# A change to a kernel

A Trainium2 kernel in Tile. Each change is traced through the code before it is run; then its result is given, and at the end why.

## The inputs

From the reference program:

~~~python
D_MODEL = 2048
BATCH = 1
SEQ = 256
DEPTH = 1
GRID_W = 64
CTX_LEN = 256
HEAD_DIM = 128
NA_HEADS = 4
DN_HEADS = 4
FT_GROUPS = 4
SG_GROUPS = 4
N_BRANCH = 4
W_NA = NA_HEADS * HEAD_DIM
W_DN = DN_HEADS * HEAD_DIM
W_FT = FT_GROUPS * HEAD_DIM
W_SG = SG_GROUPS * HEAD_DIM
W_BR = W_NA
NA_WIN_R = 8
NA_WIN_C = 16
DN_CHUNK = 64
DN_CONV = 5
SG_CHUNK = 128
D_FF = ((8 * D_MODEL + 3 * 256 - 1) // (3 * 256)) * 256
N_MOD = 6
IN_SPLITS = (W_NA, W_NA, W_NA, 3 * W_DN, W_DN, 2 * DN_HEADS, 2 * DN_HEADS, W_FT, W_SG, W_SG)
D_IN = sum(IN_SPLITS)
EPS = 1e-6
NEG_INF = -1e30
kernel_name = "hybrid_dit_natten_deltanet_fnet_gmlp"
_drawn_inputs = setup_inputs
def setup_inputs(seed: int = 0) -> dict:
    key = jax.random.key(seed)
    ks = iter(jax.random.split(key, 40))
    f32 = jnp.float32
    def nrm(shape, scale):
        return jax.random.normal(next(ks), shape, f32) * scale
    def gain(shape):
        return 1.0 + nrm(shape, 0.02)
    dt = jnp.exp(jax.random.uniform(next(ks), (DEPTH, 2, DN_HEADS), f32, math.log(1e-3), math.log(1e-1)))
    return {
        "x": nrm((BATCH, SEQ, D_MODEL), 1.0),
        "c": nrm((BATCH, D_MODEL), 1.0),
        "ctx": nrm((BATCH, CTX_LEN, D_MODEL), 1.0),
        "c_ctx": nrm((D_MODEL,), 1.0),
        "w_ada": nrm((DEPTH, D_MODEL, N_MOD * D_MODEL), 0.5 * D_MODEL ** -0.5),
        "b_ada": nrm((DEPTH, N_MOD * D_MODEL), 0.02),
        "norm1_w": gain((DEPTH, D_MODEL)),
        "norm2_w": gain((DEPTH, D_MODEL)),
        "w_in": nrm((DEPTH, D_MODEL, D_IN), D_MODEL ** -0.5),
        "na_qnorm": gain((DEPTH, HEAD_DIM)),
        "na_knorm": gain((DEPTH, HEAD_DIM)),
        "na_rpb": nrm((DEPTH, NA_HEADS, 2 * NA_WIN_R - 1, 2 * NA_WIN_C - 1), 0.5),
        "dn_conv": nrm((DEPTH, DN_CONV, 3 * W_DN), DN_CONV ** -0.5),
        "dn_a_log": jnp.log(jax.random.uniform(next(ks), (DEPTH, 2, DN_HEADS), f32, 1.0, 16.0)),
        "dn_dt_bias": dt + jnp.log(-jnp.expm1(-dt)),
        "dn_onorm": gain((DEPTH, HEAD_DIM)),
        "sg_w": nrm((DEPTH, SG_GROUPS, SG_CHUNK, SG_CHUNK), SG_CHUNK ** -0.5),
        "sg_b": nrm((DEPTH, SG_GROUPS, SG_CHUNK), 0.02),
        "sg_vnorm": gain((DEPTH, W_SG)),
        "w_gate": nrm((DEPTH, N_BRANCH, D_MODEL, D_MODEL), D_MODEL ** -0.5),
        "b_gate": nrm((DEPTH, N_BRANCH, D_MODEL), 0.02),
        "w_branch": nrm((DEPTH, N_BRANCH, W_BR, D_MODEL), W_BR ** -0.5),
        "w_out": nrm((DEPTH, D_MODEL, D_MODEL), D_MODEL ** -0.5),
        "ffn_w1": nrm((DEPTH, D_MODEL, D_FF), D_MODEL ** -0.5),
        "ffn_w3": nrm((DEPTH, D_MODEL, D_FF), D_MODEL ** -0.5),
        "ffn_w2": nrm((DEPTH, D_FF, D_MODEL), D_FF ** -0.5),
    }
def setup_inputs(seed=0):
    import zlib
    import numpy as np
    out = dict(_drawn_inputs(seed))
    spreads = {}
    factors = {'norm1_w': 8.0,
     'norm2_w': 8.0,
     'na_qnorm': 8.0,
     'na_knorm': 8.0,
     'na_rpb': 8.0,
     'dn_onorm': 8.0,
     'sg_b': 8.0,
     'sg_vnorm': 8.0,
     'b_gate': 8.0}
    for name, (base, spread) in spreads.items():
        noise = np.random.default_rng([zlib.crc32(name.encode()), seed]).standard_normal(out[name].shape)
        drawn = base * np.exp(spread * noise) if base else spread * noise
        out[name] = jnp.asarray(drawn.astype(out[name].dtype))
    for name, factor in factors.items():
        out[name] = (out[name] * factor).astype(out[name].dtype)
    return out
~~~

## The kernel

This version passes the check below. Parts that the changes do not touch are left out, as marked.

~~~python
from contextlib import ExitStack
import numpy as np
import concourse.bacc as bacc
import concourse.bass as bass
import concourse.tile as tile
from concourse import mybir
from concourse.bass_utils import run_bass_kernel_spmd
F32 = mybir.dt.float32
F32R = mybir.dt.float32r
BF16 = mybir.dt.bfloat16
AF = mybir.ActivationFunctionType
ALU = mybir.AluOpType
# ... lines 13 to 15 left out
P = 128
D = 2048
T = 256
KT = D // P
NH = 4
DH = 128
DFF = 5632
NF = DFF // 512
EPS = 1e-6
NEG = -1e30
ISD = DH ** -0.5
C_BADA, C_N1, C_N2, C_CONV, C_QN, C_KN = 0, 96, 112, 128, 188, 189
NCOLS = 190
# ... lines 29 to 35 stand in the diff
def _ada_on_pe(t):
    return t in PE_ADA
class Event:
    def __init__(self):
        self.t = None
class Issue:
    def __init__(self):
        self.tune(CFG.get("hopA", CFG["hop"]), CFG.get("winA", CFG["win"]), CFG.get("hoppA", CFG["hopp"]), CFG.get("winA0", 3.0))
        self.now = 0.0
        self.clk = {"V": 0.0, "A": 0.0, "G": 0.0}
        self.table = None
# ... lines 47 to 52 stand in the diff
        self.count += 1
        lane = [prio, self.count, gen, self.now, None, None]
        self.lanes.append(lane)
        self.lanes.sort(key=lambda l: l[:2])
        self._step(lane)
    def _step(self, lane):
        lane[4] = next(lane[2], None)
        if lane[4] is None:
            self.lanes.remove(lane)
    def _turn(self, lane):
        what, arg = lane[4][:2]
        if what == "wait":
            if arg.t is None:
                return False
            lane[3] = max(lane[3], arg.t)
        elif what == "poll":
            if not arg():
                return False
            lane[3] = max(lane[3], self.now)
        elif what == "set":
            arg.t = lane[3] + (self.HOP if lane[5] else 0.0)
        elif what == "delay":
            lane[3] += arg
        elif what == "P":
            if lane[3] + ((self.HOP if lane[0] < 4 else self.hopp) if lane[5] else 0.0) > self.now:
                return False
            self.now += arg
            lane[3] = self.now
        else:
            window = self.win0 if lane[0] < 4 else self.win
            ready = lane[3] + ((self.HOP if lane[0] < 4 else CFG["hopb"]) if lane[5] not in (None, what) else 0.0)
            if ready > self.now + CFG["eps"] or self.clk[what] > self.now + window:
                return False
            cost = arg
            if what == "A" and len(lane[4]) > 2 and lane[4][2] != self.table:
                self.table = lane[4][2]
                cost += 1.3
            self.clk[what] = max(self.clk[what], ready) + cost
            lane[3] = self.clk[what]
        if what in ("P", "V", "A", "G"):
            lane[5] = what
        elif what != "set":
            lane[5] = None
        self._step(lane)
        return True
    def pump(self):
        moved = True
        while moved:
            moved = False
            for lane in list(self.lanes):
# ... lines 103 to 110 stand in the diff
                if ev.t is not None:
                    break
                self.now += 0.1
                self.pump()
            assert ev.t is not None
            while self.now < ev.t:
                self.now = min(ev.t, self.now + 0.3)
                self.pump()
    def drain(self):
        for _ in range(100000):
            if not self.lanes:
                return
            self.now += 0.1
            self.pump()
        raise AssertionError
def build(ctx, tc, A, dbg=None):
    nc = tc.nc
    V, S, G, PE = nc.vector, nc.scalar, nc.gpsimd, nc.tensor
    def out_dbg(name, ap):
        if dbg is not None and name in dbg:
            nc.gpsimd.dma_start(dbg[name], ap)
    def pool(name, bufs=1, **kw):
        return tc.tile_pool(name=name, bufs=bufs, **kw)
    cp = ctx.enter_context(pool("const"))
    rawp = ctx.enter_context(pool("raw", 3))
    hip = ctx.enter_context(pool("hi", 3))
    lop = ctx.enter_context(pool("lo", 3))
    sp = ctx.enter_context(pool("small", 2))
    pacc = ctx.enter_context(pool("pacc", 4, space=PSUM))
    dram = ctx.enter_context(pool("dram", 1, space=DRAM))
    def acc_tile():
        return pacc.tile([P, 512], F32, name="acc")
    cols = cp.tile([P, NCOLS], F32, name="cols")
    mats = cp.tile([P, NMATS], F32, name="mats")
    ident = mats[:, M_ID:M_ID + P]
# ... lines 146 to 148 left out
    mod = cp.tile([P, 96], F32, name="mod")
    V.memset(mod, 0.0)
    epsc = gpar[:, 16:17]
    V.memset(epsc, EPS)
    def mean_rsqrt(out, in_, scale):
        S.activation(out, in_, AF.Sqrt, bias=epsc, scale=scale)
        V.reciprocal(out, out)
    hp = ctx.enter_context(pool("h"))
    s1 = ExitStack()
    y8 = s1.enter_context(pool("y8", 4))
    cb = hp.tile([P, D], F32, name="cb")
    hH = hp.tile([P, KT, T], F32R, name="hH")
    hL = hp.tile([P, KT, T], F32R, name="hL")
    kdn = hp.tile([P, 4, 512], F32, name="kdn")
    vdn = hp.tile([P, 4, 512], F32, name="vdn")
    ab = hp.tile([P, 4, 16], F32, name="ab")
    hp.tile([P, 32], F32, name="gap")
    kna = y8.tile([P, 4, 512], F32, name="kna", tag="y8")
    vna = y8.tile([P, 4, 512], F32, name="vna", tag="y8")
    first_inst = len(nc.cur_bb.bb.instructions)
    iq = Issue()
    bank = [ctx.enter_context(pool(f"ps{i}", space=PSUM)) for i in range(4)]
    def ps_bank(i):
        return bank[i].tile([P, 512], F32, name="ps")
    def pin():
        last = {}
        for inst in list(nc.cur_bb.bb.instructions)[first_inst:]:
            if inst.engine in last:
# ... lines 177 to 186 stand in the diff
    def queue(srcs, n_ada=0):
        for j, src in enumerate(srcs):
            plan.append(("w", src, 4))
            for _ in range(n_ada * (j + 1) // len(srcs) - n_ada * j // len(srcs)):
                if ada_rest:
                    plan.append(("ada", ada_rest.pop(0), 4))
    ada_of = [[u * 16 + kt for kt in range(k0, k0 + gn) for u in (0, 1)] for k0, gn in GROUPS] + [list(range(32, 32 + ATAIL))]
    w_of = [[("w8", W_IN[b, k0 // 4][:, k0 % 4:k0 % 4 + gn], gn) for b in range(4)] for k0, gn in GROUPS]
    for item in CFG.get("start", "a0 x0 x1 s0 s1 a16 w0 a1 a17 x2 x3 w1 w2 w3 s2 s3 s4").split():
        n = int(item[1:])
        plan.append(w_of[0][n] if item[0] == "w" else ({"a": "ada", "x": "x", "s": "s"}[item[0]], n, 0 if item[0] == "s" else 4))
    n_start = len(plan)
    plan += [("ada", t, 4) for t in ada_of[0] if ("ada", t, 4) not in plan[:24]]
    for gi in range(len(GROUPS)):
        n = len(ada_of[gi + 1])
        for b in range(4):
            if gi:
                plan.append(w_of[gi][b])
            plan += [("ada", t, 4) for t in ada_of[gi + 1][n * b // 4:n * (b + 1) // 4] if ("ada", t, 4) not in plan[:24]]
    PROJ = (7, 5, 6, 4)
    GATES = (3, 2, 0)
    for b in PROJ:
        queue([W_IN[b, g] for g in range(4)], CFG["nproj"])
    for n, i in enumerate(GATES):
# ... lines 211 to 213 left out
        queue(srcs, CFG["ngate"][n])
    queue([W_IN[9, g] for g in range(4)], CFG["nz"])
    queue([w for c in range(4) for w in [W_GATE[1, c, g] for g in range(4)] + [W_BR[1, c]]], CFG["ndn"])
    queue([A["w_out"][c, g] for c in range(3) for g in range(4)], CFG["nout"])
    queue([A["w_out"][3, g] for g in range(4)])
    assert len(ada_rest) <= 16
    for f in range(NF):
        queue([A[w][f, g] for w in ("w1", "w3") for g in range(4)], 2 if f else 0)
    assert not ada_rest
    queue([A["w2"][c, f] for c in range(4) for f in range(NF)])
    n_half = sum(n // 2 for kind, _, n in plan if kind in ("w", "w8"))
    raws = {}
    arrived, used = [Event() for _ in plan], [Event() for _ in plan]
    split_done, mm_done = [Event() for _ in range(n_half)], [Event() for _ in range(n_half)]
    ada_done, ada_lat = {t: Event() for t in range(96)}, {t: Event() for t in range(32)}
    cT_done, cb_done, ccb_done = Event(), Event(), Event()
    halves, pa_free = [], [Event()]
    pa_free[0].t = 0.0
# ... lines 232 to 263 stand in the diff
        yield "wait", arrived[e]
        raw = raws.pop(e).rearrange("p k c -> p (k c)")
        if _ada_on_pe(t):
            w3 = raw.rearrange("p (k c) -> p k c", k=KT)
            yield "wait", cT_done
            before, own = pa_free[-1], Event()
            pa_free.append(own)
            yield "wait", before
# ... lines 272 to 283 stand in the diff
            yield "V", 0.1
            V.tensor_copy(modA[:, :, t], pa[:, P:P + 2])
            yield "set", own
            yield "set", ada_lat[t]
        elif t < 32:
            yield "wait", cb_done
            yield "V", cv(D)
# ... lines 291 to 298 stand in the diff
        else:
            limit = max(iq.now, arrived[e].t) + CFG.get('slack', 1)
            yield "poll", lambda: len(halves) - state["k"] >= 2 or iq.now >= limit
            yield "V", cv(D)
            V.scalar_tensor_tensor(raw, raw, 1.0, cb, ALU.mult, ALU.mult, accum_out=mod[:, t:t + 1])
# ... lines 304 to 312 stand in the diff
                if k in late:
                    for ev in late[k][0]:
                        yield "wait", ev
                    both = late[k][1]()
                    hi, lo = both[:, 0], both[:, 1]
                else:
                    if len(ring["half"]) >= 3:
                        yield "wait", mm_done[ring["half"][-3]]
                    ring["half"].append(k)
                    hi = hip.tile([P, 2, 512], F32R, name="whi")
                    lo = lop.tile([P, 2, 512], F32R, name="wlo")
                yield "A", ca(1024)
                S.copy(hi, raws[e][:, 2 * q:2 * q + 2])
                yield "V", cv(1024)
                V.tensor_tensor(lo, raws[e][:, 2 * q:2 * q + 2], hi.bitcast(F32), ALU.subtract)
                halves.append((hi, lo))
                yield "set", split_done[k]
                k += 1
            del raws[e]
            yield "set", used[e]
    accs_free = []
    def acc_pair():
        res = []
        for _ in range(2):
            if len(accs_free) >= 4:
                iq.stall(accs_free[-4])
            accs_free.append(Event())
            res.append((acc_tile(), accs_free[-1]))
        return [r[0] for r in res], [r[1] for r in res]
    def half_block(accs, xs, kt0, start, stop, seeded=False):
# ... lines 343 to 345 left out
        hi, lo = halves[k]
        for acc, (xh, xl, off) in zip(accs, xs):
# ... lines 348 to 353 left out
        mm_done[k].t = iq.now
    def half_blocks(accs, xs, kts, n0, ready, done, cut=1):
        k0 = state["k"]
        state["k"] += len(kts)
        for a, acc in enumerate(accs):
            for c in range(cut if a else 1):
                cs = slice(512 // cut * c, 512 // cut * (c + 1)) if a else slice(0, 512)
                for n, kt0 in enumerate(kts):
                    iq.stall(split_done[k0 + n], *ready[n][a])
                    hi, lo = halves[k0 + n]
                    xh, xl, off = xs[n][a]
# ... lines 365 to 370 left out
                    if a == len(accs) - 1 and c == cut - 1:
                        mm_done[k0 + n].t = iq.now
                if done:
                    done[a + c].t = iq.now + iq.HOP
    def blocks(accs, xs, n, seeded=False):
# ... lines 376 to 378 left out
        done.t = iq.now + iq.HOP
        return done
    lat = [(hH, hL, 0), (hH, hL, P)]
    proj_done = {}
    def project(b, outt, following=None):
        accs, free = acc_pair()
# ... lines 385 to 387 left out
        blocks(accs, lat, 4)
        def evac():
            for tt in range(2):
                yield "A", ca(512)
                S.copy(outt[:, tt], accs[tt])
                yield "set", free[tt]
            yield "set", done
        iq.add(evac(), 1)
    sa = ExitStack()
# ... lines 397 to 409 stand in the diff
    wab4 = ap1.tile([P, 32 * (KT + 3)], F32R, name="wabr")
    wabr = wab4.rearrange("p (k c) -> p k c", c=32)
    G.memset(wab4[:, 32 * KT:].bitcast(F32), 0.0)
    xg = [xp.tile([P, D], F32, name="xt") for _ in range(4)]
# ... lines 414 to 420 stand in the diff
    hc = {}
# ... lines 422 to 483 stand in the diff
        yield "V", 0.35
# ... lines 485 to 502 stand in the diff
            if s_ and gi not in hc:
                if gi > 1:
                    yield "wait", group_done[gi - 2]
# ... lines 506 to 519 stand in the diff
            yield "A", ca(n)
            S.copy(oh, hs)
            yield "V", cv(n)
            V.tensor_tensor(ol, hs, oh.bitcast(F32), ALU.subtract)
            for u in us:
                yield "set", h_done[s_][kt][u]
    accA, accA_free = {}, []
    evac_done = {}
    def seed_lane(gi, b, tt, slot):
        if slot >= 4:
            yield "wait", accA_free[slot - 4]
        acc = acc_tile()
        if gi:
            yield "wait", evac_done[gi - 1, b, tt]
            yield "A", ca(512)
            S.copy(acc, acc_sb[b][:, tt])
        accA[gi, b, tt] = acc
        yield "set", seeded[gi, b, tt]
    def evac_lane(gi, b, tt, done, slot):
        yield "wait", done
        yield "A", ca(512)
# ... lines 541 to 560 stand in the diff
    order[0] += [(b, 0, tt, j) for bs, tts in (((2,), (0, 1)), ((0, 1, 2), (2,)), ((0, 1, 2), (3,)), ((3,), range(4)))
                 for b in bs for tt in tts for j in range(2)]
    seq_ab = [(gi, b, tt) for gi in range(len(GROUPS)) for b, q, tt, j in order[gi] if q == j == 0]
# ... lines 564 to 573 stand in the diff
        pt = ps_bank(3)
        for tt in range(4):
            PE.transpose(pt[:, 32 * tt:32 * tt + 32], abT[:, P * tt:P * tt + P], ident[0:32, 0:32])
        pt = pt[:, 0:P].rearrange("p (t c) -> p t c", t=4)
        yield "A", 0.2
        S.copy(ab, pt[:, :, 0:16])
# ... lines 580 to 591 stand in the diff
            acc = accA[gi, b, tt]
            xh, xl = (hH[:, kt], hL[:, kt]) if s_ == 0 else (hc[gi][0][:, kt - k0], hc[gi][1][:, kt - k0])
# ... lines 594 to 607 stand in the diff
                        for xx in (hH[:, kt], hL[:, kt]) if s_ == 0 else (hc[gi][0][:, kt - k0], hc[gi][1][:, kt - k0]):
                            PE.matmul(abp[:, T * s_:T * s_ + T], wab4[:, 32 * kt:32 * kt + P], xx, start=n_ab == 0,
                                      stop=kt == KT - 1, skip_group_check=True)
                            n_ab += 1
                    iq.pe(0.22 * gn)
                if gi == len(GROUPS) - 1:
                    iq.add(ab_lane(), 1)
        group_done[gi].t = iq.now
    iq.stall(ab_done, *(evac_done[len(GROUPS) - 1, b, tt] for b in range(4) for tt in range(4)))
    if CFG.get('onlyA'):
        iq.lanes = []
        sa.close()
# ... lines 620 to 625 stand in the diff
    dsm = sc.enter_context(pool("dsm"))
    dsm.tile([P, 24], F32, name="gap")
    mgp = sc.enter_context(pool("mg"))
    gq = sc.enter_context(pool("gq", 2))
    mg0 = mgp.tile([P, 2, 2, 512], F32, name="mg0")
    sb = ExitStack()
    bp = sb.enter_context(pool("bp"))
    def pr_tile(name):
        return bp.tile([P, 2, 512], F32, name=name, tag="pr", bufs=3)
    def y_split(yh, yl, src, n):
        yield "A", ca(n)
        S.copy(yh, src)
        yield "V", cv(n)
        V.tensor_tensor(yl, src, yh.bitcast(F32), ALU.subtract)
    def rsqrt_steps(out, in_, scale):
        yield "A", 0.2, "sqrt"
        S.activation(out, in_, AF.Sqrt, bias=epsc, scale=scale)
        yield "V", 0.1
        V.reciprocal(out, out)
    decays_done, k_done, kt_done, qt_done = (Event() for _ in range(4))
# ... lines 646 to 655 left out
        tiles, b = room
# ... lines 657 to 662 left out
        for tt in range(2 * ns):
# ... lines 664 to 666 left out
        out = tiles("cv")[:, 0:2 * T].rearrange("p (s t) -> p s t", s=2)[:, 0:ns]
# ... lines 668 to 694 left out
        S.activation(gg, gg, AF.Exp, scale=-1.0)
        S.activation(eal, gpar[:, 0:8], AF.Exp)
        yield "A", 0.2, "ln"
        S.activation(gg, gg, AF.Ln, bias=one)
# ... lines 699 to 730 left out
    def k_lane():
        yield from conv_back(kdn, 1, (lambda n: bp.tile([P, 2 * (T + 4)], F32, name=n), 0))
        for tt in range(4):
# ... lines 734 to 739 left out
        for tt in range(4):
# ... lines 741 to 746 left out
    def na_norm(src, n, dst, wc, x, done):
# ... lines 748 to 750 left out
        for tt in range(n):
# ... lines 752 to 758 left out
        for tt in range(n):
            s4 = src[:, tt].rearrange("p (h d) -> p h d", h=NH)
# ... lines 761 to 767 left out
            S.activation(dst[:, :, P * tt:P * tt + P], tp.rearrange("p (h t) -> p h t", h=NH), AF.Copy,
                         scale=cols[:, wc:wc + 1])
# ... lines 770 to 774 left out
    def na_lane(qna, qt):
# ... lines 776 to 781 left out
        for h in range(NH):
            bias = bp.tile([P, T], F32, name=f"bias{qt}")
# ... lines 784 to 816 left out
            ts_ = slice(P * qt, P * qt + P)
# ... lines 818 to 823 left out
        for tt in range(2):
# ... lines 825 to 870 left out
        for tt in range(2):
# ... lines 872 to 899 left out
    def dn_stage(dp):
# ... lines 901 to 910 left out
        ev = {n: Event() for n in ("kt0", "kt1", "kt2", "kt3", "bm0", "bm1", "q", "qv", "y", "scan0", "scan1")}
# ... lines 912 to 920 left out
        def qv_lane():
            room = (lambda n: dp.tile([P, 2 * (T + 4)], F32, name=n, tag={"pad": "l20", "cv": "l21"}[n]), 1)
            for t in range(4):
                yield "wait", ev[f"kt{t}"]
# ... lines 925 to 942 left out
        def bm_lane(x):
            for t in range(4):
                yield "wait", ev[f"kt{t}"]
            for tt in ((2, 3), (0, 1))[x]:
# ... lines 947 to 957 left out
                for d in range(2):
# ... lines 959 to 970 left out
                    for b in range(4):
                        ps_ = slice(32 * b, 32 * b + 32)
                        src = Bm[d][tt][ps_, :, 32 * b:32 * b + 32]
# ... lines 974 to 1082 left out
        def scan_lane(d):
            yield "wait", ev["y"]
            yield "wait", ev["qv"]
# ... lines 1086 to 1183 left out
    def request_gate(key):
        gate_waits[key] = accs_free[-4:-2]
# ... lines 1186 to 1188 left out
    def bias_lane():
        for n, key in enumerate(GATE_SEQ):
# ... lines 1191 to 1196 left out
            yield "wait", gate_wanted[key]
            for ev in gate_waits[key]:
# ... lines 1199 to 1204 left out
    def gate_lane(i, cbk, ga, gfree, st, prev):
        first = i == GATES[0]
        yield "wait", prev
        if first and cbk == 2:
            yield "wait", na_done
            merged.append(y8.tile([P, 2, 2, 512], F32, name="mg1", tag="y8"))
# ... lines 1211 to 1213 left out
        for tt in range(2):
# ... lines 1215 to 1219 left out
        for tt in range(2):
# ... lines 1221 to 1247 left out
    def row_lane(dst, rows, m0, done):
        for t in range(m0, m0 + 16):
            if t in ada_done:
                yield "wait", ada_done[t]
# ... lines 1252 to 1270 left out
    dn = {}
    dn_open = Event()
    def dn_start():
        for ev in na_half:
            yield "wait", ev
        yield "set", na_done
        for ev in (k_done, decays_done, yst_done, yft_done):
# ... lines 1278 to 1307 left out
    iq.add(row_lane(g1r, dp.tile([16, P], F32, name="rows", tag="l11"), 32, g1_done), 5)
    x2 = [hp.tile([P, D], F32, name="x2", tag=n) for n in ("kdn", "vdn")]
    for tt in range(2):
# ... lines 1311 to 1315 left out
    def ydn_lane():
# ... lines 1317 to 1323 left out
        for tt in range(2):
# ... lines 1325 to 1335 left out
        for tt in range(2):
# ... lines 1337 to 1344 left out
        for tt in range(2):
# ... lines 1346 to 1351 left out
            ts_ = slice(P * tt, P * tt + P)
# ... lines 1353 to 1383 left out
    a2 = hp.tile([P, KT], F32, name="a2")
# ... lines 1385 to 1390 left out
    def a2_lane():
        for m0 in (48, 64):
            for t in range(m0, m0 + 16):
                if t in ada_done:
                    yield "wait", ada_done[t]
# ... lines 1396 to 1415 left out
    def xn_lane(tt):
# ... lines 1417 to 1422 left out
        for c in range(4):
            if c not in xn:
                xn[c] = t4((P, 2, 512), "xn") if c < 3 else None
            if c > 1:
                yield "wait", h2_done[tt][4 * c - 8 + CFG.get('xw', 0)]
# ... lines 1428 to 1431 left out
    def h2_lane(parts, b):
        for kt, tts in parts:
            for tt in tts:
                yield "wait", xn_done[tt][kt // 4]
            n = P * len(tts)
            ts_ = slice(P * tts[0], P * tts[0] + n)
            yield "P", 0.23 * len(tts)
            hs = ps_bank(b)[:, 0:2 * n].rearrange("p (k t) -> p k t", k=2)
# ... lines 1440 to 1453 left out
    for tt in range(2):
# ... lines 1455 to 1460 left out
    for cbk in range(4):
        accs, free = acc_pair()
        done = [Event(), Event()]
        for tt in range(2):
# ... lines 1465 to 1486 left out
    def ffn_lane(f, a1_, f1, d1, st):
        yield "wait", d1
        us = [ff["uq"].tile([P, 512], F32, name="us") for _ in range(2)]
        for tt in range(2):
# ... lines 1491 to 1495 left out
        for tt in range(2):
# ... lines 1497 to 1499 left out
        for tt in range(2):
# ... lines 1501 to 1504 left out
            ks, ts_ = slice(4 * f, 4 * f + 4), slice(P * tt, P * tt + P)
# ... lines 1506 to 1527 left out
            iq.add(row_lane(g2r, up_.tile([16, P], F32, name="rows"), 80, g2_done), 5)
# ... lines 1529 to 1536 left out
        for c0, ev in zip(range(512 * cbk, 512 * cbk + 512, n), done):
# ... lines 1538 to 1546 left out
    for cbk in range(4):
        accs, free = acc_pair()
        done = [Event() for _ in range(3)]
        for tt in range(2):
# ... lines 1551 to 1567 left out
def _mats():
    i = np.arange(P)
    p, f = i[:, None], i[None, :]
    up, lo = (p <= f), (p >= f)
    parts = [p == f, np.where(up, 0.0, NEG), np.where(lo, 0.0, NEG), p // 32 == f // 32]
# ... lines 1573 to 1582 left out
def _window():
    col = np.arange(64)
    start = np.clip(col - 8, 0, 48)
    win = (col[None, :] >= start[:, None]) & (col[None, :] < start[:, None] + 16)
# ... lines 1587 to 1593 left out
    ca = np.ascontiguousarray
# ... lines 1595 to 1632 left out
    A = {n: nc.dram_tensor(n, a.shape, mybir.dt.from_np(a.dtype), kind="ExternalInput").ap() for n, a in arrays.items()}
# ... lines 1634 to 1640 left out
~~~

## The check

Each version is built for the chip and then run in the instruction-level simulator with its race detector on. The run must end, and the outputs must be finite and agree with the reference within bounds. A version can fail by a data race, a semaphore race, a deadlock, NaN or inf, wrong values, a read of memory that it has not written, or a refusal by the build. The simulator fills memory that was never written with NaN and refuses most reads of bytes that still belong to an earlier tile. Tile gives a tile its slot at its first write; tiles of one tag take their slots in the order in which the code first writes them, while other ready work may be reordered; a deadlock over slots is found when the kernel is built. The race detector takes semaphore waits and drains, with what follows from them, as order. Queue order serves between TensorE's matmuls and transposes, except in the row-tile case below; on another engine it does not order a compute instruction's write after an earlier compute instruction's read, whatever the distance. It also counts as data races, when nothing orders them, two engines on one PSUM bank and 32-partition quadrant, reads included; two matmuls from different row tiles of one tiling mode into one bank and quadrant; and two Pool instructions in which different Q7 cores both read or both write the same 16 partitions, the cores being counted from each operand's start partition. A wait on an engine's compute instruction covers its earlier compute instructions. Most reads of SBUF or PSUM bytes last written under another tensor's name are refused, padding included.

## Change 1, to the kernel above

~~~diff
--- before.py
+++ after.py
@@ -29,7 +29,7 @@
 M_ID, M_EF, M_EB, M_BD = (128 * i for i in range(4))
 NMATS = 512
 AHEAD = 3000
-CFG = {'cvpos': 3, 'cv': 0, 'qv': 0, 'dn': 0, 'ev': 2000, 'evp': 0, 'evx': 0, 'evf': 0, 'evA': 0, 'ahead': 3000, 'adahp': 0, 'proj': {7: 2, 4: 2, 5: 2, 6: 2, 8: 2, 9: 2}, 'gate': {2: 1, 3: 1, 0: 1, 1: 3}, 'wout': [4, 4, 4, 0], 'hopp': 0.2, 'hopb': 0.25, 'hop': 0.2, 'win': 0.5, 'eps': 0.1, 'nz': 1, 'ndn': 11, 'nout': 4, 'groups': [[0, 2], [2, 2], [4, 2], [6, 2], [8, 2], [10, 2], [12, 2], [14, 2]], 'pe': [1, 18], 'pa': 5, 'atail': 8, 'nproj': 2, 'ngate': [9, 0, 8], 'start': 'a0 s0 x0 x1 s1 a16 w0 a1 a17 x2 w1 x3 w2 w3 s2 s3 s4', 'px1': 2, 'psp': 3, 'hoppA': 0.25, 'winA': 0.5, 'winA0': 1, 'hopA': 0.1, 'cw': [0, 0], 'ph1': 1, 'pseed': 0, 'pevac': 1, 'slack': 0.5}
+CFG = {'cfirst': [1, 2, 3], 'step': 0.15, 'cvpos': 3, 'cv': 0, 'qv': 0, 'dn': 0, 'ev': 2000, 'evp': 0, 'evx': 0, 'evf': 0, 'evA': 0, 'ahead': 3000, 'adahp': 0, 'proj': {7: 2, 4: 2, 5: 2, 6: 2, 8: 2, 9: 2}, 'gate': {2: 1, 3: 1, 0: 1, 1: 3}, 'wout': [4, 4, 4, 0], 'hopp': 0.2, 'hopb': 0.25, 'hop': 0.2, 'win': 0.5, 'eps': 0.1, 'nz': 1, 'ndn': 11, 'nout': 4, 'groups': [[0, 2], [2, 2], [4, 4], [8, 4], [12, 2], [14, 2]], 'pe': [0, 1, 18, 20], 'pa': 5, 'atail': 0, 'nproj': 2, 'ngate': [9, 0, 16], 'start': 'a0 a16 x0 w0 x1 w1 a1 a17 w2 a2 x2 a18 x3 w3 a3 s2 s3 s4', 'px1': 2, 'psp': 3, 'hoppA': 0.25, 'winA': 0.5, 'winA0': 1, 'hopA': 0.1, 'ph1': 1, 'pseed': 0, 'pevac': 1, 'slack': 0.5, 'rateA': ((0.14, 960), (0.17, 1110), 0.683, 0.62), 'warm': (22, 20, 5, 5, 8), 't0': 42.0, 'xv': 2}
 GROUPS = tuple(tuple(g) for g in CFG.get('groups', ((0, 2), (2, 2), (4, 4), (8, 4), (12, 4))))
 ATAIL = CFG['atail']
 PE_ADA = tuple(CFG.get('pe',(0, 1, 2, 4, 5, 6, 7, 8, 10, 12, 14)))
@@ -47,6 +47,7 @@
         self.dma = 0.0
         self.lanes = []
         self.count = 0
+        self.step = CFG["step"]
     def tune(self, hop, win, hopp, win0=3.0):
         self.HOP, self.win, self.hopp, self.win0 = hop, win, hopp, win0
     def add(self, gen, prio=5):
@@ -103,8 +104,10 @@
                 while lane[4] is not None and self._turn(lane):
                     moved = True
     def pe(self, cost):
-        self.now += cost
-        self.pump()
+        while cost > 0:
+            self.now += min(cost, self.step)
+            cost -= self.step
+            self.pump()
     def stall(self, *events):
         for ev in events:
             for _ in range(100000):
@@ -177,10 +180,11 @@
                 tc.add_manual_dep(inst, last[inst.engine], mybir.DependencyInfo(
                     mybir.DependencyClass.NoSync, mybir.DependencyReason.DATA), reason="program order")
             last[inst.engine] = inst.name
+    rate = {"V": CFG["rateA"][0], "A": CFG["rateA"][1], "mm": CFG["rateA"][2], "dma": CFG["rateA"][3]}
     def cv(n):
-        return 0.07 + n / 960
+        return rate["V"][0] + n / rate["V"][1]
     def ca(n):
-        return 0.09 + n / 1200
+        return rate["A"][0] + n / rate["A"][1]
     W_IN, W_GATE, W_BR = A["w_in"], A["w_gate"], A["w_branch"]
     plan = []
     ada_rest = list(range(32 + ATAIL, 96))
@@ -232,32 +236,30 @@
     state = {"k": 0}
     ring = {"raw": [], "y8": [], "half": []}
     late = {}
-    def dma_start():
-        yield from dma_lane(range(n_start))
-        iq.add(dma_lane([e for e in range(n_start, len(plan)) if plan[e][0] == "w8"]), 0)
-        iq.add(dma_lane([e for e in range(n_start, len(plan)) if plan[e][0] != "w8"]), 0)
+    def dma_one(e):
+        kind, src, n = plan[e]
+        if kind == "s":
+            dst, src = small[src]
+            nc.sync.dma_start(dst, src)
+            iq.dma = max(iq.dma, iq.now) + 0.3
+        elif kind == "x":
+            raws[e] = xg[src]
+            nc.sync.dma_start(raws[e], A["x" if src < 2 else "ctx"][:, src % 2])
+        else:
+            ring["y8" if kind == "w8" else "raw"].append(used[e])
+            raws[e] = (y8 if kind == "w8" else rawp).tile([P, n, 512], F32, name="raw", tag="y8" if kind == "w8" else "raw")
+            nc.sync.dma_start(raws[e], src if kind != "ada" else A["w_ada"][src].rearrange("p (k c) -> p k c", k=4))
+        iq.dma = max(iq.dma, iq.now) + rate["dma"] * n
+        arrived[e].t = iq.dma + 1.9
     def dma_lane(entries):
         for e in entries:
             kind, src, n = plan[e]
-            if kind == "s":
-                dst, src = small[src]
-                nc.sync.dma_start(dst, src)
-                iq.dma = max(iq.dma, iq.now) + 0.3
-                arrived[e].t = iq.dma + 1.9
-                continue
-            if kind == "x":
-                raws[e] = xg[src]
-                nc.sync.dma_start(raws[e], A["x" if src < 2 else "ctx"][:, src % 2])
-            else:
-                r = ring["y8" if kind == "w8" else "raw"]
-                depth = 2 if kind == "w8" else 3
-                if len(r) >= depth:
-                    yield "wait", r[-depth]
-                r.append(used[e])
-                raws[e] = (y8 if kind == "w8" else rawp).tile([P, n, 512], F32, name="raw", tag="y8" if kind == "w8" else "raw")
-                nc.sync.dma_start(raws[e], src if kind != "ada" else A["w_ada"][src].rearrange("p (k c) -> p k c", k=4))
-            iq.dma = max(iq.dma, iq.now) + 0.74 * n
-            arrived[e].t = iq.dma + 1.9
+            r = ring["y8" if kind == "w8" else "raw"]
+            depth = 2 if kind == "w8" else 3
+            if len(r) >= depth:
+                free = r[-depth]
+                yield "poll", lambda: free.t is not None and free.t <= iq.now
+            dma_one(e)
             if kind == "ada":
                 iq.add(ada_lane(e, src), CFG.get('pa', 1) if src < 32 + ATAIL else 3)
     def ada_lane(e, t):
@@ -272,12 +274,12 @@
             yield "P", 0.0
             pa = ps_bank(2)
             for q in range(4):
-                yield "P", 0.86
+                yield "P", 0.9
                 for kt in range(4 * q, 4 * q + 4):
                     PE.matmul(pa[0:2, 0:P], cT[:, kt], w3[:, kt], start=kt == 0, stop=kt == KT - 1)
             yield "set", used[e]
             rows = ap1.tile([2, P], F32, name="rows", bufs=1)
-            yield "A", 0.16
+            yield "A", 0.2
             S.copy(rows, pa[0:2, 0:P])
             yield "P", 0.02
             PE.transpose(pa[:, P:P + 2], rows, ident[0:2, 0:2])
@@ -291,8 +293,8 @@
             V.scalar_tensor_tensor(junk, raw, 1.0, cb, ALU.mult, ALU.mult, accum_out=modA[:, 0, t:t + 1])
             yield "set", ada_lat[t]
             yield "wait", ccb_done
-            if t in (16, 17):
-                yield "wait", h_done[0][t - 16][CFG.get('cw', [0, 1])[t - 16]]
+            if t in CFG["cfirst"]:
+                yield "wait", ada_lat[t + 16]
             yield "V", cv(D)
             V.scalar_tensor_tensor(raw, raw, 1.0, ccb, ALU.mult, ALU.mult, accum_out=modA[:, 1, t:t + 1])
             yield "set", used[e]
@@ -304,9 +306,9 @@
             yield "set", used[e]
         yield "set", ada_done[t]
     def split_lane():
-        k = 0
+        k = 4
         for e, (kind, _, n) in enumerate(plan):
-            if kind not in ("w", "w8"):
+            if kind not in ("w", "w8") or e < n_start:
                 continue
             yield "wait", arrived[e]
             for q in range(n // 2):
@@ -397,13 +399,13 @@
     xp = sa.enter_context(pool("xp", 4))
     hcp = sa.enter_context(pool("hcp", 2))
     ap1 = sa.enter_context(pool("ap1"))
-    SQV = tuple(CFG.get('sqv', ()))
     ccb = ap1.tile([P, D], F32, name="ccb")
     cT = ap1.tile([P, KT, 2], F32, name="cT")
     modA = ap1.tile([P, 2, 32], F32, name="modA")
     a1 = ap1.tile([P, 2, KT], F32, name="a1")
     sh = ap1.tile([P, 2, KT], F32, name="sh")
     bp1 = ap1.tile([P, KT], F32, name="bp1")
+    bn1 = ap1.tile([P, KT], F32, name="bn1")
     rx = ap1.tile([P, 4], F32, name="rx")
     junk = ap1.tile([P, D], BF16, name="junk", tag="junk")
     wab = ap1.tile([P, KT, 16], F32, name="wab")
@@ -414,7 +416,7 @@
     acc_sb = [kdn, vdn, kna, vna]
     abp = ps_bank(3)
     x_ready = [[[Event() for _ in range(2)] for _ in GROUPS] for _ in range(2)]
-    cols_done, wab_done, mods_lat = Event(), Event(), [Event() for _ in range(2)]
+    wab_done = Event()
     mods_done = [Event() for _ in range(KT)]
     h_done = [[[Event() for _ in range(2)] for _ in range(KT)] for _ in range(2)]
     group_done = [Event() for _ in GROUPS]
@@ -422,62 +424,24 @@
     warm = ap1.tile([P, 1], F32, name="warm")
     small = [(ident, A["mats"][:, M_ID:M_ID + P]), (cols, A["cols"]), (wab, A["w_ab"]), (mats[:, P:], A["mats"][:, P:]),
              (gpar[:, 0:16], A["gpar"].partition_broadcast(P))]
-    crow = [y8.tile([1, D], F32, name="crow", tag="y8") for _ in range(2)]
-    sqrt_done = Event()
-    def c_lane():
-        S.activation(warm, epsc, AF.Silu)
-        nc.sync.dma_start(crow[0], A["c"])
-        nc.sync.dma_start(crow[1], A["c_ctx"])
-        nc.sync.dma_start(cT, A["cT"])
-        iq.table = "silu"
-        yield "G", 2.2
-        G.partition_broadcast(cb, crow[0], channels=P)
-        yield "A", ca(D), "silu"
-        S.activation(cb, cb, AF.Silu)
-        yield "A", 0.12
-        S.activation(cT, cT, AF.Silu)
-        yield "set", cT_done
-        yield "set", cb_done
-    def cc_lane():
-        yield "G", 2.2
-        G.partition_broadcast(ccb, crow[1], channels=P)
-        yield "A", ca(D), "silu"
-        S.activation(ccb, ccb, AF.Silu)
-        yield "set", ccb_done
-        yield "A", 0.1, "sqrt"
-        S.activation(warm, epsc, AF.Sqrt)
-        yield "set", sqrt_done
+    crow = [t.rearrange("p a b -> p (a b)")[0:1] for t in (kdn, vdn)]
     def x_lane(s_, u):
         xt = xg[2 * s_ + u]
         r = rx[:, 2 * s_ + u:2 * s_ + u + 1]
-        yield "wait", arrived[plan.index(("x", 2 * s_ + u, 4))]
-        if 2 * s_ + u in SQV:
-            yield "V", cv(D)
-            V.scalar_tensor_tensor(junk, xt, 1.0, xt, ALU.mult, ALU.mult, accum_out=r)
-        else:
-            yield "A", ca(D) + 0.1
-            S.activation(vdn.rearrange("p a b -> p (a b)"), xt, AF.Square, accum_out=r)
-        yield "wait", sqrt_done
-        yield "A", 0.2, "sqrt"
-        S.activation(r, r, AF.Sqrt, bias=epsc, scale=1.0 / D)
-        yield "V", 0.1
-        V.reciprocal(r, r)
         for gi, (k0, gn) in enumerate(GROUPS):
+            if not gi:
+                continue
             if gi > 1:
                 yield "wait", h_done[s_][sum(GROUPS[gi - 2]) - 1][u]
             xs = xt[:, P * k0:P * (k0 + gn)]
-            if s_ == 0:
-                yield "V", 0.07 + gn * P / 1850
+            if s_ == 0 and gi < CFG["xv"]:
+                yield "V", 0.1 + gn * P / 1000
                 V.tensor_scalar(xs, xs, r, None, ALU.mult)
             else:
                 yield "A", ca(gn * P)
                 S.activation(xs, xs, AF.Copy, scale=r)
             yield "set", x_ready[s_][gi][u]
     def small_lane():
-        yield "wait", arrived[plan.index(("s", 1, 0))]
-        yield "V", 0.1
-        V.tensor_scalar(bp1, cols[:, C_BADA + 16:C_BADA + 32], 1.0, None, ALU.add)
-        yield "set", cols_done
         yield "wait", arrived[plan.index(("s", 2, 0))]
         yield "A", 0.3
         S.copy(wabr[:, 0:KT, 0:16], wab)
@@ -485,18 +449,15 @@
         V.tensor_tensor(wabr[:, 0:KT, 16:32], wab, wabr[:, 0:KT, 0:16].bitcast(F32), ALU.subtract)
         yield "set", wab_done
     def mods_lane():
-        yield "wait", cols_done
-        for kt in range(KT):
-            parts = [slice(0, 1), slice(1, 2)] if kt < 2 else [slice(0, 2)]
-            for ev, ss in zip((ada_lat, ada_done)[-len(parts):], parts):
-                yield "wait", ev[kt]
-                yield "V", 0.08
-                V.tensor_scalar(sh[:, ss, kt], modA[:, ss, kt], cols[:, C_BADA + kt:C_BADA + kt + 1], None, ALU.add)
-                yield "wait", ev[16 + kt]
-                yield "V", 0.08
-                V.tensor_scalar(a1[:, ss, kt], modA[:, ss, 16 + kt], bp1[:, kt:kt + 1], cols[:, C_N1 + kt:C_N1 + kt + 1],
-                                ALU.add, ALU.mult)
-                yield "set", mods_lat[kt] if ev is ada_lat else mods_done[kt]
+        for kt in range(2, KT):
+            yield "wait", ada_done[kt]
+            yield "A", 0.2
+            S.activation(sh[:, :, kt], modA[:, :, kt], AF.Identity, bias=cols[:, C_BADA + kt:C_BADA + kt + 1])
+            yield "wait", ada_done[16 + kt]
+            yield "A", 0.2
+            S.activation(a1[:, :, kt], modA[:, :, 16 + kt], AF.Identity, bias=bn1[:, kt:kt + 1],
+                         scale=cols[:, C_N1 + kt:C_N1 + kt + 1])
+            yield "set", mods_done[kt]
     def h_lane(s_, parts, banks):
         for gi, kt, us in parts:
             k0, gn = GROUPS[gi]
@@ -506,14 +467,13 @@
                 hc[gi] = [hcp.tile([P, 4, T], F32R, name=n) for n in ("hcH", "hcL")]
             for u in us:
                 yield "wait", x_ready[s_][gi][u]
-            yield "wait", arrived[plan.index(("s", 0, 0))]
             n = P * len(us)
             ts_ = slice(P * us[0], P * us[0] + n)
             yield "P", 0.12 * len(us)
             hs = ps_bank(banks[us[0]])[:, 0:n]
             for i, u in enumerate(us):
                 PE.transpose(hs[:, P * i:P * i + P], xg[2 * s_ + u][:, P * kt:P * kt + P], ident)
-            yield "wait", mods_lat[kt] if kt < 2 and s_ == 0 else mods_done[kt]
+            yield "wait", mods_done[kt]
             oh, ol = ((hH, hL)[i][:, kt, ts_] if s_ == 0 else hc[gi][i][:, kt - k0, ts_] for i in range(2))
             yield "A", ca(n) + 0.15
             S.activation(hs, hs, AF.Identity, bias=sh[:, s_, kt:kt + 1], scale=a1[:, s_, kt:kt + 1])
@@ -541,20 +501,6 @@
         S.copy(acc_sb[b][:, tt], accA[gi, b, tt])
         yield "set", accA_free[slot]
         yield "set", evac_done[gi, b, tt]
-    iq.now, iq.dma, iq.clk["G"] = 2.6, 2.2, 2.6
-    iq.add(c_lane(), 0)
-    iq.add(cc_lane(), 0)
-    iq.add(dma_start(), 0)
-    iq.add(small_lane(), 0)
-    for s_ in range(2):
-        for u in range(2):
-            iq.add(x_lane(s_, u), CFG.get('px1', 5) if s_ else 0)
-    iq.add(split_lane(), CFG.get('psp', 0))
-    iq.add(mods_lane(), 0)
-    late_parts = [(gi, kt, (0, 1)) for gi, (k0, gn) in enumerate(GROUPS[1:], 1) for kt in range(k0, k0 + gn)]
-    for s_ in range(2):
-        first = [(0, kt, (u,)) for kt in range(2) for u in range(2)]
-        iq.add(h_lane(s_, first + late_parts, (s_, s_)), CFG.get('ph1', 1) if s_ else 0)
     seeded, n_ab = {}, 0
     order = [[(b, q, tt, j) for b in range(4) for q in range(gn // 2) for tt in range(4) for j in range(2)] for _, gn in GROUPS]
     order[0] = [(b, 0, tt, j) for j in range(2) for b in range(2) for tt in range(2)]
@@ -564,10 +510,9 @@
     for slot, key in enumerate(seq_ab):
         seeded[key], evac_done[key] = Event(), Event()
         accA_free.append(Event())
-    for slot, key in enumerate(seq_ab):
-        iq.add(seed_lane(*key, slot), CFG.get('pseed', 1))
-    abT, ab_done = ap1.tile([32, 512], F32, name="abT", tag="junk"), Event()
+    ab_done = Event()
     def ab_lane():
+        abT = ap1.tile([32, 512], F32, name="abT", tag="junk")
         yield "A", 0.5
         S.copy(abT, abp[0:32])
         yield "P", 0.4
@@ -580,12 +525,234 @@
         yield "V", 0.15
         V.tensor_tensor(ab, ab, pt[:, :, 16:32], ALU.add)
         yield "set", ab_done
+    def start_up():
+        entry = {(kind, src): e for e, (kind, src, _) in enumerate(plan[:n_start]) if kind != "w8"}
+        entry.update((("w8", b), e) for e in range(n_start) for b in range(4) if plan[e] is w_of[0][b])
+        hc[0] = [hcp.tile([P, 4, T], F32R, name=n) for n in ("hcH", "hcL")]
+        for dst, src in zip(crow, ("c", "c_ctx")):
+            S.dma_start(dst, A[src])
+        for dst, src in small[0:2]:
+            S.dma_start(dst, src)
+        S.activation(warm, epsc, AF.Silu)
+        nc.sync.dma_start(cT, A["cT"])
+        for e in range(n_start):
+            dma_one(e)
+        def fill(n):
+            for _ in range(n):
+                PE.matmul(abp[0:96, 0:96], mod, mod, start=True, stop=True)
+        fill(CFG["warm"][0])
+        S.activation(cT, cT, AF.Silu)
+        for row in crow:
+            S.activation(row, row, AF.Silu)
+        S.activation(warm, epsc, AF.Sqrt)
+        G.partition_broadcast(cb, crow[0], channels=P)
+        G.partition_broadcast(ccb, crow[1], channels=P)
+        V.tensor_scalar(bp1, cols[:, C_BADA + 16:C_BADA + 32], 1.0, None, ALU.add)
+        V.tensor_tensor(bn1, bp1, cols[:, C_N1:C_N1 + KT], ALU.mult)
+        pas, row2 = {}, {}
+        def ada_pe(t, k0=0, k1=KT):
+            w3 = raws[entry["ada", t]].rearrange("p a c -> p (a c)").rearrange("p (k c) -> p k c", k=KT)
+            if not k0:
+                pas[t] = ps_bank(2)
+            for kt in range(k0, k1):
+                PE.matmul(pas[t][0:2, 0:P], cT[:, kt], w3[:, kt], start=kt == 0, stop=kt == KT - 1)
+        def ada_rows(t, on_v):
+            row2[t] = ap1.tile([2, P], F32, name="rows", bufs=1)
+            (V.tensor_copy if on_v else S.copy)(row2[t], pas[t][0:2, 0:P])
+        def ada_out(t):
+            PE.transpose(pas[t][:, P:P + 2], row2[t], ident[0:2, 0:2])
+            V.tensor_copy(modA[:, :, t], pas[t][:, P:P + 2])
+        def ada_v(t, s_):
+            raw = raws[entry["ada", t]].rearrange("p k c -> p (k c)")
+            V.scalar_tensor_tensor(raw if s_ else junk, raw, 1.0, ccb if s_ else cb, ALU.mult, ALU.mult,
+                                   accum_out=modA[:, s_, t:t + 1])
+        def shift(kt):
+            V.tensor_scalar(sh[:, :, kt], modA[:, :, kt], cols[:, C_BADA + kt:C_BADA + kt + 1], None, ALU.add)
+        def scale(kt, ss):
+            V.tensor_scalar(a1[:, ss, kt], modA[:, ss, 16 + kt], bp1[:, kt:kt + 1], cols[:, C_N1 + kt:C_N1 + kt + 1],
+                            ALU.add, ALU.mult)
+        def square(n):
+            S.activation(kna.rearrange("p a b -> p (a b)"), xg[n], AF.Square, accum_out=rx[:, n:n + 1])
+            S.activation(rx[:, n:n + 1], rx[:, n:n + 1], AF.Sqrt, bias=epsc, scale=1.0 / D)
+        def recip(n):
+            V.reciprocal(rx[:, n:n + 1], rx[:, n:n + 1])
+        def rows_v(n):
+            V.tensor_scalar(xg[n][:, 0:2 * P], xg[n][:, 0:2 * P], rx[:, n:n + 1], None, ALU.mult)
+        def rows_a(n):
+            S.activation(xg[n][:, 0:2 * P], xg[n][:, 0:2 * P], AF.Copy, scale=rx[:, n:n + 1])
+        hs = {}
+        def turn(n):
+            if n // 2 not in hs:
+                hs[n // 2] = ps_bank(n // 2).rearrange("p (k t) -> p k t", k=2)
+            for kt in range(2):
+                PE.transpose(hs[n // 2][:, kt, P * (n % 2):P * (n % 2) + P], xg[n][:, P * kt:P * kt + P], ident)
+        def parts(n, kt):
+            ts_ = slice(P * (n % 2), P * (n % 2) + P)
+            oh, ol = ((hH, hL) if n < 2 else hc[0])
+            return hs[n // 2][:, kt, ts_], oh[:, kt, ts_], ol[:, kt, ts_]
+        def h_hi(n, kt):
+            src, oh, _ = parts(n, kt)
+            S.activation(src, src, AF.Identity, bias=sh[:, n // 2, kt:kt + 1], scale=a1[:, n // 2, kt:kt + 1])
+            S.copy(oh, src)
+        def h_lo(n, kt):
+            src, oh, ol = parts(n, kt)
+            V.tensor_tensor(ol, src, oh.bitcast(F32), ALU.subtract)
+        def w_hi(b):
+            hi, lo = hip.tile([P, 2, 512], F32R, name="whi"), lop.tile([P, 2, 512], F32R, name="wlo")
+            S.copy(hi, raws[entry["w8", b]])
+            halves.append((hi, lo))
+        def w_lo(b):
+            hi, lo = halves[b]
+            V.tensor_tensor(lo, raws[entry["w8", b]], hi.bitcast(F32), ALU.subtract)
+        def mm(b, n, kt):
+            if (0, b, n) not in accA:
+                accA[0, b, n] = acc_tile()
+            hi, lo = halves[b]
+            oh, ol = ((hH, hL) if n < 2 else hc[0])
+            off = P * (n % 2)
+            for i, (xx, ww) in enumerate(((oh, hi), (ol, hi), (oh, lo))):
+                PE.matmul(accA[0, b, n], xx[:, kt, off:off + P], ww[:, kt], start=kt == i == 0, stop=kt == 1 and i == 2)
+        def evac(b, n):
+            S.copy(acc_sb[b][:, n], accA[0, b, n])
+        ada_pe(0)
+        ada_rows(0, True)
+        ada_out(0)
+        shift(0)
+        fill(CFG["warm"][1])
+        ada_v(16, 0)
+        scale(0, slice(0, 1))
+        square(0)
+        recip(0)
+        rows_v(0)
+        w_hi(0)
+        turn(0)
+        h_hi(0, 0)
+        w_lo(0)
+        h_lo(0, 0)
+        fill(CFG["warm"][2])
+        ada_v(16, 1)
+        scale(0, slice(1, 2))
+        mm(0, 0, 0)
+        square(1)
+        recip(1)
+        rows_v(1)
+        fill(CFG["warm"][3])
+        turn(1)
+        h_hi(1, 0)
+        w_hi(1)
+        h_lo(1, 0)
+        w_lo(1)
+        ada_pe(1)
+        ada_v(17, 0)
+        mm(0, 1, 0)
+        ada_rows(1, False)
+        w_hi(2)
+        mm(1, 0, 0)
+        ada_out(1)
+        shift(1)
+        scale(1, slice(0, 1))
+        mm(1, 1, 0)
+        for n in range(2):
+            h_hi(n, 1)
+            h_lo(n, 1)
+        w_lo(2)
+        ada_v(17, 1)
+        scale(1, slice(1, 2))
+        for n in range(2):
+            mm(0, n, 1)
+            evac(0, n)
+        square(2)
+        ada_v(2, 0)
+        recip(2)
+        for n in range(2):
+            mm(1, n, 1)
+        evac(1, 0)
+        rows_a(2)
+        for n in range(2):
+            for kt in range(2):
+                mm(2, n, kt)
+        ada_pe(18, 0, CFG["warm"][4])
+        turn(2)
+        for kt in range(2):
+            h_hi(2, kt)
+            h_lo(2, kt)
+        evac(1, 1)
+        ada_v(2, 1)
+        square(3)
+        recip(3)
+        evac(2, 0)
+        evac(2, 1)
+        rows_a(3)
+        ada_v(3, 0)
+        for b in range(3):
+            for kt in range(2):
+                mm(b, 2, kt)
+        ada_pe(18, CFG["warm"][4], KT)
+        turn(3)
+        ada_rows(18, True)
+        for kt in range(2):
+            h_hi(3, kt)
+            h_lo(3, kt)
+        ada_out(18)
+        ada_v(3, 1)
+        for b in range(3):
+            evac(b, 2)
+            for kt in range(2):
+                mm(b, 3, kt)
+        w_hi(3)
+        w_lo(3)
+        for b in range(3):
+            evac(b, 3)
+    start_up()
+    iq.now, iq.dma, iq.table = CFG["t0"], CFG["t0"] - 7, "sqrt"
+    iq.clk.update(V=iq.now + 0.5, A=iq.now + 0.5, G=13.0)
+    for e in range(n_start):
+        arrived[e].t = used[e].t = iq.now - 16
+    for e, item in enumerate(CFG["start"].split()):
+        if item in ("w3", "a3", "a18", "a2"):
+            used[e].t = iq.now - {"w3": 0, "a3": 1, "a18": 4, "a2": 9}[item]
+    for k in range(3):
+        mm_done[k].t = split_done[k].t = iq.now - 2 + k
+        ring["half"].append(k)
+    split_done[3].t = iq.now
+    ring["half"].append(3)
+    for t in (0, 16, 1, 17, 2, 18, 3):
+        ada_lat[t].t = ada_done[t].t = iq.now - 0.5
+    cT_done.t = cb_done.t = ccb_done.t = 14.0
+    for s_ in range(2):
+        for kt in range(2):
+            for u in range(2):
+                h_done[s_][kt][u].t = iq.now - 1
+    for slot, key in enumerate(seq_ab):
+        if slot < 12:
+            accA_free[slot].t = evac_done[key].t = iq.now + 0.5
+    iq.now = CFG["t0"] - 9
+    iq.add(dma_lane([e for e in range(n_start, len(plan)) if plan[e][0] != "w8"]), 0)
+    iq.add(dma_lane([e for e in range(n_start, len(plan)) if plan[e][0] == "w8"]), 0)
+    for n in range(10):
+        iq.pump()
+        iq.now = CFG["t0"] - 8 + 0.8 * n
+    iq.now = CFG["t0"]
+    iq.add(small_lane(), 0)
+    for s_ in range(2):
+        for u in range(2):
+            iq.add(x_lane(s_, u), CFG.get('px1', 5) if s_ else 0)
+    iq.add(split_lane(), CFG.get('psp', 0))
+    iq.add(mods_lane(), 0)
+    late_parts = [(gi, kt, (0, 1)) for gi, (k0, gn) in enumerate(GROUPS[1:], 1) for kt in range(k0, k0 + gn)]
+    for s_ in range(2):
+        iq.add(h_lane(s_, late_parts, (s_, s_)), CFG.get('ph1', 1) if s_ else 0)
+    for slot, key in enumerate(seq_ab):
+        if slot >= 12:
+            iq.add(seed_lane(*key, slot), CFG.get('pseed', 1))
     for gi, (k0, gn) in enumerate(GROUPS):
         k_first, n_q = state["k"], gn // 2
         state["k"] += 4 * n_q
         for b, q, tt, j in order[gi]:
             k = k_first + n_q * b + q
             s_, off, kt = tt // 2, P * (tt % 2), k0 + 2 * q + j
+            if gi == 0 and b < 3:
+                continue
             last = q == n_q - 1 and j == 1
             iq.stall(split_done[k], seeded[gi, b, tt], h_done[s_][kt][tt % 2])
             hi, lo = halves[k]
@@ -594,14 +761,14 @@
             for n, (xx, ww) in enumerate(((xh, hi), (xl, hi), (xh, lo))):
                 PE.matmul(acc, xx[:, off:off + P], ww[:, j], start=gi + q + j + n == 0,
                           stop=last and n == 2, skip_group_check=gi > 0)
-            iq.pe(0.64)
+            iq.pe(rate["mm"])
             if last:
                 done = Event()
                 done.t = iq.now + iq.HOP
                 iq.add(evac_lane(gi, b, tt, done, seq_ab.index((gi, b, tt))), CFG.get('pevac', 1))
             if (tt, j) == (3, 1):
                 mm_done[k].t = iq.now
-            if (b, tt) == (0, 3) and last:
+            if (b, tt) == ((0, 3) if gi else (3, 3)) and last:
                 iq.stall(wab_done)
                 for s_ in range(2):
                     for kt in range(k0, k0 + gn):
@@ -620,6 +787,8 @@
         s1.close()
         return pin()
     iq.tune(CFG["hop"], CFG["win"], CFG["hopp"])
+    iq.step = 9.0
+    rate.update({"V": (0.07, 960), "A": (0.09, 1200), "dma": 0.74})
     accs_free.extend(accA_free[-4:])
     sa.close()
     sc = ExitStack()
~~~

### Trace

1. Hunks in order.
- CFG: new `groups`, `pe` [0, 1, 18, 20], `atail` 0, `ngate`, `start`; sizes of y8 loads.
- `Issue.step`, `pe`, `rate`: the Python issue model only.
- `dma_one`/`dma_lane`: rings `raw` (3 slots) and `y8` (4 slots); polls replace waits.
- `ada_lane`: costs, `cfirst` wait.
- `split_lane`: `k = 4`, skips start entries.
- New tile `bn1`; events removed.
- `crow` becomes partition 0 of `kdn`, `vdn`; `c_lane`, `cc_lane` removed; `x_lane` loses its square and group 0.
- `small_lane`, `mods_lane` (ScalarE Identity), `h_lane` waits.
- `abT` created inside `ab_lane`, tag `junk`.
- `start_up`: banks ps0 to ps3, `pacc`, `hip`, `lop`, `hcp`, `rows`, `junk`, `kna`.
- Main loop skips `gi == 0 and b < 3`; the `abp` matmuls of group 0 move to `(3, 3)`.
- Rates are reset after phase A.

2. Plan counts. Groups give ada lists kt and 16+kt covering 0..31; the tail list is empty. Start holds a0, a16, a1, a17, a2, a18, a3, all within `plan[:24]`, so none is queued twice. Later entries cannot fall inside the first 24 before their own comprehension. `ada_rest` holds 64 entries. Removed before the assert: 4×2 + (9+0+16) + 1 + 11 + 4 = 49, leaving 15 ≤ 16. The FFN loop removes up to 2×10 = 20, so the list empties.

3. Halves. w0..w3 have n = 2, one half each, k = 0..3; `w_hi(0..3)` append in that order and `split_lane` starts at 4. Group 0 advances `state["k"]` by 4; group 1 uses 4..7, group 2 (n_q = 2) 8..15. `hc` tiles `[P, 4, T]` fit gn = 4. A `[P, 4, 512]` F32 load equals the size of `kna` in tag `y8`.

4. Do the slot rings deadlock, with all start loads issued on the sync queue? Raw ring: a0, a16, a1 take three slots; a17 needs a0 released (after `ada_pe(0)`), a2 needs a16 (after `ada_v(16, 1)`), a18 needs a1 (`ada_pe(1)`), a3 needs a17 (`ada_v(17, 1)`). Each releasing instruction depends only on loads earlier in the queue. `ada_v(2, 0)` comes after `ada_v(16, 1)` on VectorE.
y8: `kna` is now first written by `square(0)`, which follows w0..w3 in code order. The four loads take the four slots, so `kna` needs w0 released. That needs `w_hi(0)` on ScalarE, which `pin` places after `square(0)` by its "program order" edge on each engine. This looks like a cycle.

5. Testing that cycle. Code order of first writes in tag `y8`: `dma_one` over all start entries writes w0, w1, w2, w3, then `square(0)` writes `kna`. With `y8 = pool("y8", 4)`, `kna` is the fifth tile. Tiles of one tag are first written in code order, so `kna` cannot overtake w3, although w3 is late in the queue. Releases available:
- w0: readers `S.copy(hi, raws[entry["w8", b]])` in `w_hi(0)` and the subtract in `w_lo(0)`.
- w1, w2, w3: readers `w_hi(1)`, `w_hi(2)`, `w_hi(3)`, all ScalarE, and the subtracts in `w_lo(1)`, `w_lo(2)`, `w_lo(3)`.
The sequence is `square(0)`, `recip(0)`, `rows_v(0)`, `w_hi(0)`. `pin` adds `tc.add_manual_dep(inst, last[inst.engine], ...)` for every instruction from `first_inst` on, so on ScalarE `w_hi(0)` is chained behind both activations of `square(0)`. Every other `w_hi` stands further back on the same chain. `S.activation(kna.rearrange(...), xg[n], AF.Square, ...)` waits for a slot; every slot waits for a ScalarE copy behind it.

6. A second path to the same cycle runs over VectorE. `w_lo(0)` follows `recip(0)` and `rows_v(0)` on VectorE, and `recip(0)` reads `rx[:, 0:1]`, written by `square(0)`. It also reads `hi` from `w_hi(0)`. With the VectorE chain alone, w0 is released only after `square(0)` has run. The other loads are likewise held: `w_lo(1)`, `w_lo(2)`, `w_lo(3)` come later on that chain.

7. Why the passing code is free of this. There the scratch output was `vdn`, an untagged single tile of `hp`, and `depth = 2 if kind == "w8"` kept two w8 tiles live, leaving two slots for `kna` and `vna`, first written at evacuation. The new `for e in range(n_start): dma_one(e)` has no depth test; the old start went through `dma_lane` with `yield "wait", r[-depth]`. That wait is gone for w2 and w3. The printed `pin()` call is in the `onlyA` branch; the call at the end of the full build is in lines left out. The function and its purpose of fixing program order are printed. The Trainium skill does not say in which order the tiles of one tag take their slots.

8. Does later use of y8 add pressure? After start-up, `kna` and `vna` hold two slots and `dma_lane` polls `r[-2]`. The first later w8 load is written around t0−9 (w2's event at −16), before `vna` is first written by `evac_lane(0, 3, ·)`. Live then: `kna`, w3, the new load, one more after w3 is split, then `vna`: four. That part fits; the fault is confined to `square(0)`.

9. PSUM in start-up. `fill` writes `abp[0:96, 0:96]` with `start=True, stop=True` from zeroed `mod`. The later `start=n_ab == 0` matmul writes 128 partitions and clears the bits of the bank. The Trainium skill, "PSUM — Partial Sum Buffer", states that such a matmul clears the bank's bits on the quadrants written, so columns 256..511 are overwritten on first touch. `mm` groups in `pacc`: (0,0), (0,1), (1,0), (1,1) take four tiles; (2,0) follows `evac(0, n)`. Later (0..2,2) open with (2,0), (2,1) evacuated; (0,3) is the fourth; (1,3) follows `evac(0, 2)`. Bank 2: `pas[0]`, `pas[1]`, `pas[18]` are each finished before the next. `turn(1)` writes `hs[0]` beside columns that ScalarE and VectorE touch; Tile serializes same-bank pairs within one tile.

10. Writers before reads. `crow` rows are loaded, passed through Silu in place, broadcast, then overwritten by `evac(0, ·)` and `evac(1, ·)` under the same names. `shift(0)` reads `modA[:, :, 0]` from `ada_out(0)`; `shift(1)` precedes `h_hi(n, 1)`; `scale(1, slice(0, 1))` follows `ada_v(17, 0)`. `bn1 = bp1 × norm1_w`, so `modA·n1 + bn1` equals `(modA + bp1)·n1`. `square(2)` and `square(3)` scribble on `kna` before `evac(2, 0)`: order is `square(3)`, `recip(3)`, `evac(2, 0)`, so no sum is lost. `mods_lane` for kt 2 needs t = 2 and 18, both done; kt 3 waits on `ada_done[19]`.

11. `abT` shares tag `junk` with one slot; `ab_lane` starts within the last group, after its `abp` matmuls, when the ada reads through `junk` for t < 32 are written. `bn1` adds 64 bytes, and `hcp` and `y8` keep their sizes.

12. Weighing. Values, PSUM groups and first reads close. The one fault found is the slot cycle of steps 4 to 6: four w8 loads fill tag `y8`, `kna` needs a fifth slot at `square(0)`, and every release stands behind that instruction in pinned order. It holds on every schedule and arises at build, ahead of any race in simulation. The forecast is a deadlock over slots found when the kernel is built.

Verdict before the run: it deadlocks (chance of passing: 12 in 100).

### Result

The version deadlocked.

~~~text
DeadlockException: Deadlock detected!
Tile raw_161 (needed by I-162, InstDMACopy from kernel.py::251) is waiting for a slot of tag 'raw' (without tag= or offset=, a tile's tag is its name) of pool 'raw' (bufs=3); all of that tag's slots are held by raw_147, raw_155, raw_157.
If the tiles on a line above must be live at the same time, raise bufs= for their tag or give some of them another tag.
  line 1804, in kernel: with tile.TileContext(nc) as tc:
~~~

## Trying a fix

Step 5 found it. By DMA order, `raw_161` is a2; `raw_147`, `raw_155`, `raw_157` are a16, a1, a17. Freeing a16 needs `ada_v(16, 1)`, behind `square(0)`, whose `kna` follows w3 in tag `y8`; w3 queues behind a2. The scratch needs a tile outside `y8`.

~~~diff
--- before.py
+++ after.py
@@ -573,5 +573,5 @@
                             ALU.add, ALU.mult)
         def square(n):
-            S.activation(kna.rearrange("p a b -> p (a b)"), xg[n], AF.Square, accum_out=rx[:, n:n + 1])
+            S.activation(hH[:, KT // 2:].rearrange("p k t -> p (k t)"), xg[n], AF.Square, accum_out=rx[:, n:n + 1])
             S.activation(rx[:, n:n + 1], rx[:, n:n + 1], AF.Sqrt, bias=epsc, scale=1.0 / D)
         def recip(n):
~~~

`hH[:, KT // 2:]` holds 8 × 256 = 2048 elements, needs no new slot, and start-up uses only kt 0 and 1 of `hH`. `kna` is then first written by `evac(2, 0)`, after w0 is released and w3 can load. Later `kna`, `vna` and two loads make four slots. The risks are a hidden later deadlock or race in the rewritten start, and the F32R output beside `accum_out`; passing is the likelier end. Chance of passing: 74 in 100.

The patched version passed the check.

The pass, which is not a run on a chip, bears out that `kna` as scratch was what closed the cycle, and that an F32R output beside `accum_out` is accepted. It does not show which of the two holds on `kna` (its turn behind w3, or a fifth slot) would alone have stopped the build. The patch cures the fault for the check. It gives up only the choice of `kna` as scratch; the undivided start loads and the start-up order stay.

## Why change 1 failed

The deciding rule comes from the check's description: tiles of one tag are first written in code order. `pin` chains each engine in program order, so a tile's turn in its tag can depend on a load that stands later in the sync queue. In the earlier kernel the square wrote `vdn`, outside `y8`, so the square itself waited for no turn in `y8`.

On a chip. The build stops while the instructions are being ordered, so no program exists and nothing reaches a chip.

The trace in hindsight. The root was right, the cycle misplaced. Step 5 decided it: `kna` "cannot overtake w3".

Step 4 is false in "Each releasing instruction depends only on loads earlier in the queue": `ada_v(16, 1)` needs `square(0)`, hence w3, which is behind a2. "The four loads take the four slots" (step 4; step 12, "four w8 loads fill tag `y8`") is false of this stop too: the sync queue stops at a2, with three w8 loads ahead of it.

The cycle of five tiles in four slots in steps 5 and 6 was not reached. The last sentence of step 5 and "`kna` needs a fifth slot" in step 12 therefore do not describe this stop: the message names no tile of `y8`, and `square(0)` waits for its turn behind w3 while one slot of that tag is still free. In the patched version neither cycle remains, since `evac(2, 0)`, the first write of `kna`, follows `w_hi(0)` and `w_lo(0)` in code order, and also `ada_v(16, 1)` and `ada_pe(1)`, which free the slots that a2 and a18 need ahead of w3. Step 7 rested on the left-out final `pin()` call; the result fits its presence.

To carry over. When a scratch output moves onto a tile that shares a tag with a load ring, find that tile's first write in code order. Then check whether any slot release, in any ring on the same pinned queue, depends on that write while the ring's waiting load precedes, on that queue, a load that comes before the tile in its tag. Check also that the slot which the tile itself needs can be freed without that write.
